# A change to a kernel

A Trainium2 kernel in Tile. Each change is traced through the code before it is run; then its result is given, and at the end why.

## The inputs

From the reference program:

~~~python
D_MODEL = 1024
BATCH = 1
SEQ = 512
DEPTH = 2
D_SSD = D_MODEL
SSD_HEADDIM = 64
SSD_HEADS = D_SSD // SSD_HEADDIM
SSD_GROUPS = 4
SSD_HPG = SSD_HEADS // SSD_GROUPS
D_STATE = 128
SSD_CONV = 4
CHUNK = 128
D_FOX = D_MODEL
FOX_HEADDIM = 64
FOX_HEADS = D_FOX // FOX_HEADDIM
Q_BLOCK = 128
D_MIX = D_SSD + D_FOX
EVEN_SIZES = (D_MIX, D_SSD + 2 * SSD_GROUPS * D_STATE, SSD_HEADS, D_FOX, D_FOX, D_FOX, FOX_HEADS)
EVEN_IN = D_MIX + D_SSD + 2 * SSD_GROUPS * D_STATE + SSD_HEADS + 3 * D_FOX + FOX_HEADS
D_CONV = 2 * D_MODEL
CONV_WIDTH = 31
ODD_IN = 3 * D_CONV
N_EVEN = (DEPTH + 1) // 2
N_ODD = DEPTH // 2
EPS = 1e-6
kernel_name = "hybrid_ssd_fox_conformer_trunk"
_drawn_inputs = setup_inputs
def setup_inputs(seed: int = 0) -> dict:
    key = jax.random.key(seed)
    ks = jax.random.split(key, 20)
    f32 = jnp.float32
    def nrm(k, shape, scale):
        return jax.random.normal(k, shape, f32) * scale
    def gain(k, shape):
        return 1.0 + 0.02 * jax.random.normal(k, shape, f32)
    ne, no = N_EVEN, N_ODD
    x = jax.random.normal(ks[0], (BATCH, SEQ, D_MODEL), f32)
    dt0 = jnp.exp(jax.random.uniform(ks[5], (ne, SSD_HEADS), f32, minval=math.log(1e-3), maxval=math.log(1e-1)))
    e_dt_bias = dt0 + jnp.log(-jnp.expm1(-dt0))
    e_a_log = jnp.log(jax.random.uniform(ks[6], (ne, SSD_HEADS), f32, minval=1.0, maxval=16.0))
    return {
        "x": x,
        "e_norm_pre": gain(ks[1], (ne, D_MODEL)),
        "e_w_in": nrm(ks[2], (ne, D_MODEL, EVEN_IN), D_MODEL ** -0.5),
        "e_conv_w": nrm(ks[3], (ne, SSD_CONV, D_SSD + 2 * SSD_GROUPS * D_STATE), SSD_CONV ** -0.5),
        "e_conv_b": nrm(ks[4], (ne, D_SSD + 2 * SSD_GROUPS * D_STATE), 0.02),
        "e_dt_bias": e_dt_bias,
        "e_a_log": e_a_log,
        "e_d_skip": 1.0 + 0.1 * jax.random.normal(ks[7], (ne, SSD_HEADS), f32),
        "e_fgate_b": jax.random.uniform(ks[8], (ne, FOX_HEADS), f32, minval=1.0, maxval=6.0),
        "e_ssd_norm": gain(ks[9], (ne, D_SSD)),
        "e_w_out": nrm(ks[10], (ne, D_MIX, D_MODEL), D_MIX ** -0.5),
        "e_norm_post": gain(ks[11], (ne, D_MODEL)),
        "o_norm_pre": gain(ks[12], (no, D_MODEL)),
        "o_w_in": nrm(ks[13], (no, D_MODEL, ODD_IN), D_MODEL ** -0.5),
        "o_conv_w": nrm(ks[14], (no, CONV_WIDTH, D_CONV), CONV_WIDTH ** -0.5),
        "o_conv_b": nrm(ks[15], (no, D_CONV), 0.02),
        "o_ln_g": gain(ks[16], (no, D_CONV)),
        "o_ln_b": nrm(ks[17], (no, D_CONV), 0.02),
        "o_w_out": nrm(ks[18], (no, D_CONV, D_MODEL), D_CONV ** -0.5),
        "o_norm_post": gain(ks[19], (no, D_MODEL)),
    }
def setup_inputs(seed=0):
    import zlib
    import numpy as np
    out = dict(_drawn_inputs(seed))
    spreads = {}
    factors = {'e_ssd_norm': 3.458,
     'e_norm_post': 3.323,
     'o_norm_pre': 3.273,
     'o_ln_g': 14.768,
     'o_ln_b': 14.382,
     'o_norm_post': 17.001,
     'o_conv_b': 6.22}
    for name, (base, spread) in spreads.items():
        noise = np.random.default_rng([zlib.crc32(name.encode()), seed]).standard_normal(out[name].shape)
        drawn = base * np.exp(spread * noise) if base else spread * noise
        out[name] = __import__('jax').numpy.asarray(drawn.astype(out[name].dtype))
    for name, factor in factors.items():
        out[name] = (out[name] * factor).astype(out[name].dtype)
    return out
~~~

## The kernel

This version passes the check below. Parts that the changes do not touch are left out, as marked.

~~~python
from contextlib import ExitStack
import concourse.bass as bass
import concourse.tile as tile
from concourse import mybir
from concourse.masks import make_identity
from concourse._compat import with_exitstack
F32 = mybir.dt.float32
F32R = mybir.dt.float32r
BF16 = mybir.dt.bfloat16
AF = mybir.ActivationFunctionType
ALU = mybir.AluOpType
AX = mybir.AxisListType
P = 128
S = 512
D = 1024
NB = S // P
KT = D // P
EPS = 1e-6
NEG = -1e30
C_Z = 0
C_ZF = 1024
C_XS = 2048
C_B = 3072
C_C = 3584
C_DT = 4096
C_Q = 4112
C_K = 5136
C_V = 6160
C_F = 7184
# ... lines 30 to 36 left out
):
    nc = tc.nc
    V, G, A, T = nc.vector, nc.gpsimd, nc.scalar, nc.tensor
    x, out = x[0], out[0]
    e_w_in, e_w_out, o_w_in, o_w_out = e_w_in[0], e_w_out[0], o_w_in[0], o_w_out[0]
    cp = ctx.enter_context(tc.tile_pool(name="const", bufs=1))
    rp = ctx.enter_context(tc.tile_pool(name="raw", bufs=3))
    ep = ctx.enter_context(tc.tile_pool(name="early", bufs=3))
    eh = ctx.enter_context(tc.tile_pool(name="earlyh", bufs=1))
    qp = ctx.enter_context(tc.tile_pool(name="q", bufs=7))
    tp = ctx.enter_context(tc.tile_pool(name="t", bufs=54))
    hp = ctx.enter_context(tc.tile_pool(name="spill", bufs=8, space=bass.MemoryType.DRAM))
    lop = ctx.enter_context(tc.tile_pool(name="los", bufs=64, space=bass.MemoryType.DRAM))
    sp = ctx.enter_context(tc.tile_pool(name="small", bufs=8))
    pp = ctx.enter_context(tc.tile_pool(name="psum", bufs=8, space=bass.MemoryType.PSUM))
    ctx.enter_context(tc.manual_schedule(engines={mybir.EngineType.PE}))
    HP = 601
    LA = 6
    LB = 5
    LC = 3
    NZ = [1,2]
    GLO = [3, 11]
    uid = [0]
    def nm(s):
        uid[0] += 1
        return f"{s}_{uid[0]}"
    def t2(s, dt=F32):
        return tp.tile([P, S], dt, tag="t", name=nm(s))
    def q8(s, shape, dt=F32R):
        return qp.tile([P] + shape, dt, tag="q", name=nm(s))
    def bank(s):
        return pp.tile([P, S], F32, tag="b", name=nm(s))
    def col(s, n=1, dt=F32, parts=P):
        return sp.tile([parts, n], dt, tag=f"c{n}", name=nm(s))
    def f32(t):
        return t.bitcast(F32)
    last_table = [None]
    def act(*a, **kw):
        if last_table[0] is None:
            i = A.activation(*a, **kw)
        else:
            with tc.issue_after(last_table[0]):
                i = A.activation(*a, **kw)
        last_table[0] = i.ins
        return i
    now = [0.0]
    def mm(o, l, r, start, stop):
        T.matmul(o, l, r, start=start, stop=stop, skip_group_check=True)
        now[0] += max(o.shape[-1] / 2400 + 0.014, 0.11)
    def tr(o, i, e):
        T.transpose(o, i, e)
        now[0] += 0.09
    def mm3(o, lh, ll, rh, rl, start, stop):
        mm(o, lh, rh, start, False)
        mm(o, lh, rl, False, False)
        mm(o, ll, rh, False, stop)
    def tok(b):
        return slice(b * P, (b + 1) * P)
    def split(hi, lo, src, hi_eng, lo_eng):
        hi_eng(hi, src)
        lo_eng.tensor_tensor(lo, src, f32(hi), ALU.subtract)
    def hilo(src, n=S, eng=None, s="hl", cast=None):
        h, l = t2(s + "h", F32R)[:, :n], t2(s + "l", F32R)[:, :n]
        split(h, l, src, cast or A.copy, eng or V)
        return h, l
    def load2(src, eng):
        ts = [t2("x") for _ in range(2)]
        for i in range(2):
            eng.dma_start(ts[i], src[:, i * S : (i + 1) * S])
        return ts
    def spill(t, s):
        d = hp.tile([P, S], F32, tag="h", name=nm(s))
        nc.sync.dma_start(d, t)
        return d
    def unspill(d, s):
        t = t2(s)
        nc.sync.dma_start(t, d)
        return t
    last_load, last_cast = [None], [None]
    evacs, act_last = [], [None]
    def evacuated(i):
        evacs.append((state["run"], i.ins))
    def cast(hi, src):
        done = [i for n, i in evacs if n <= state["split"] - 3]
        if state["split"] >= JO1 and act_last[0] is not None:
            done = act_last
        if done:
            with tc.issue_after(done[-1]):
                last_cast[0] = A.copy(hi, src).ins
        else:
            last_cast[0] = A.copy(hi, src).ins
    def wload(w, r0, nk, c0, n):
        raw = rp.tile([P, 1024], F32, tag="wr", name=nm("wr"))
        last_load[0] = nc.sync.dma_start(raw[:, : nk * n].rearrange("p (k f) -> p k f", k=nk),
                                         w[r0 : r0 + nk * P, c0 : c0 + n].rearrange("(k p) f -> p k f", p=P)).ins
        return raw
    def wtiles(small):
        if small:
            return [[t2("ws", F32R) for _ in range(2)] for _ in range(2)]
        q = q8("w", [2, 1024])
        return [[q[:, 0, :]], [q[:, 1, :]]]
    def lo_load(hl, lo):
        n = 1024 // len(hl[1])
        for i, t in enumerate(hl[1]):
            nc.sync.dma_start(f32(t), lo[:, i * n : (i + 1) * n])
# ... lines 142 to 156 left out
    def lo_ahead(js):
        def load(j):
            w, r0, nk, c0, n = j.spec
            t = ep.tile([P, 1024], F32, tag="e", name=nm("pre"))
            with tc.issue_after(last_load[0]):
                nc.sync.dma_start(t.rearrange("p (k f) -> p k f", k=nk),
                                  w[r0 : r0 + nk * P, c0 : c0 + n].rearrange("(k p) f -> p k f", p=P))
            return t
        def sub(t):
            h = eh.tile([P, 1024], F32R, tag="eh", name=nm("prh"))
            for i in range(2):
                sl = slice(i * S, i * S + S)
                with tc.issue_after(last_cast[0]):
                    A.copy(h[:, sl], t[:, sl])
                V.tensor_tensor(t.bitcast(F32R)[:, sl], t[:, sl], f32(h)[:, sl], ALU.subtract)
        def store(j, t):
            j.lo = lop.tile([P, 1024], F32, tag="lo", name=nm("lo"))
            nc.sync.dma_start(j.lo, t)
# ... lines 175 to 188 left out
        def __init__(self, w, r0, nk, c0, n, run, eng=None):
            self.spec, self.run, self.make = (w, r0, nk, c0, n), run, None if w is not None else eng
            self.lo = None
            jobs.append(self)
            self.eng = eng or (V if len(jobs) % 2 else G)
            self.small = False
            if w is not None and eng is V and len(jobs) % 16 in GLO:
                self.eng = G
    def load_to(n):
        while state["loaded"] < min(n, len(jobs)):
            j = jobs[state["loaded"]]
            state["loaded"] += 1
            if j.make:
                continue
            j.raw = wload(*j.spec)
            if j.lo is not None:
                j.hl = wtiles(j.small)
                lo_load(j.hl, j.lo)
    def split_to(n):
        while state["split"] < min(n, len(jobs)):
            load_to(state["split"] + 1)
            j = jobs[state["split"]]
            with tc.high_priority(offset=100):
                j.w = j.make() if j.make else wsplit(j)
            state["split"] += 1
        load_to(n + 2)
    def chunks():
        i = state["run"]
        split_to(i + 1)
        first = True
        for _ in jobs[i].run(*jobs[i].w):
            if first:
                split_to(i + 1 + ahead.get(i, 2))
                first = False
            yield
        state["run"] = i + 1
    early = iter(())
    done = {}
    class Steps:
        def __init__(self):
            self.todo = []
            self.credit = 0.0
            self.until = 0
        def add(self, name, fn, *needs, pe=True):
            self.todo.append((name, fn, needs, pe))
        def at(self, s):
            if any(n not in done for n, _ in s[2]):
                return None
            return max([0.0] + [done[n] + d for n, d in s[2]])
        def go(self, s):
            self.todo.remove(s)
            s[1]()
            done[s[0]] = now[0]
        def step(self):
            while True:
                s = next((s for s in self.todo if self.at(s) is not None and self.at(s) <= now[0]), None)
                if s is None:
                    return False
                self.go(s)
                if s[3]:
                    return True
        def others(self):
            while True:
                s = next((s for s in self.todo if not s[3] and self.at(s) is not None and self.at(s) <= now[0]), None)
                if s is None:
                    return
                self.go(s)
        def chunk(self):
            self.others()
            left = 8 * (self.until - state["run"])
            self.credit += sum(s[3] for s in self.todo) / max(left, 8)
            while self.credit >= 1.0:
                self.credit = self.credit - 1.0 if self.step() else 0.99
                if self.credit == 0.99:
                    break
        def rest(self):
            while self.todo:
                if not self.step():
                    s = min((s for s in self.todo if self.at(s) is not None), key=self.at)
                    now[0] = max(now[0], self.at(s))
    def run(n, after=None):
        for _ in range(n):
            for c, _ in enumerate(chunks()):
                if after is not None:
                    after()
                i = state["run"]
                if 5 <= i < 13 or 26 <= i < J1 - 2:
                    if (8 * i + c) % (7 if i >= 26 else 8) == 0:
                        next(early, None)
    mark = {}
    def rstd_of(ss, n, pre=None):
        v = col("var", ss.shape[-1])
        if pre is None:
            V.tensor_scalar(v, ss, 1.0 / n, EPS, ALU.mult, ALU.add)
        else:
            V.scalar_tensor_tensor(v, ss, 1.0 / n, pre, ALU.mult, ALU.add)
        r = col("rstd", ss.shape[-1])
        mark["rstd"] = G.tensor_tensor(r, v, mhalf.to_broadcast([P, ss.shape[-1]]), ALU.pow).ins
        return r
    def sumsq(src, dst=None):
        ss = col("ss") if dst is None else dst
        n = src.shape[-1]
        junk = t2("junk") if n <= S else q8("junk", [D], F32)
        mark["sq"] = A.activation(junk[:, :n], src, AF.Square, accum_out=ss).ins
        return ss
    def part_var(ss, n):
        p = col("pre")
        V.tensor_scalar(p, ss, 1.0 / n, EPS, ALU.mult, ALU.add)
        return p
    def scaled(dst, xs):
        pre = part_var(sumsq(xs[0]), D)
        r = rstd_of(sumsq(xs[1]), D, pre)
        for t, u in zip(xs, dst):
            mark["scale"] = V.tensor_scalar(u, t, r, None, ALU.mult).ins
    def to_uT(uh, ul, half, us, g0, rows_first=False):
        def transposes(kp, b):
            for j in range(2):
                k = 2 * kp + j
                tr(pbs[kp][:, j * 256 + b * P : j * 256 + (b + 1) * P],
                   us[b][k // 4][:, k % 4 * P : (k % 4 + 1) * P], ident)
        pbs = {}
        if rows_first:
# ... lines 311 to 313 left out
        for kp in range(KT // 2):
# ... lines 315 to 327 left out
            for j in range(2):
                k = 2 * kp + j
                src = pb[:, j * 256 : (j + 1) * 256]
                g = g0[:, k : k + 1]
                V.scalar_tensor_tensor(ul[k][:, sl], src, g, f32(uh[k])[:, sl], ALU.mult, ALU.subtract)
    xq = [q8("x", [2, D], F32) for _ in range(2)]
    xb = [xq[b // 2][:, b % 2, :] for b in range(NB)]
    v1 = cp.tile([88, P], F32, name="v1")
    v2 = cp.tile([64, P], F32, name="v2")
    for i in range(2):
        nc.sync.dma_start(xb[0][:, i * S : (i + 1) * S], x[tok(0), i * S : (i + 1) * S])
    A.dma_start(v1[0:8, :], e_norm_pre[0].rearrange("(t p) -> t p", p=P))
    for i in range(2):
        nc.sync.dma_start(xb[1][:, i * S : (i + 1) * S], x[tok(1), i * S : (i + 1) * S])
    ident = cp.tile([P, P], F32, name="ident")
    make_identity(nc, ident)
    mhalf = cp.tile([P, 1], F32, name="mhalf")
    G.memset(mhalf, -0.5)
    A.activation(col("warm"), mhalf, AF.Square)
    ones = cp.tile([P, P], F32, name="ones")
    G.memset(ones, 1.0)
    mrow = t2("mrow")[:, :P]
    G.memset(mrow, 0.0)
    G.affine_select(out=mrow, in_=mrow, compare_op=ALU.is_ge, fill=NEG, base=0,
                    pattern=[[-1, P]], channel_multiplier=1)
    maskT = cp.tile([P, P], F32, name="maskT")
    G.memset(maskT, 0.0)
    G.affine_select(out=maskT, in_=maskT, compare_op=ALU.is_ge, fill=NEG, base=0,
                    pattern=[[1, P]], channel_multiplier=-1)
    identb = cp.tile([P, P], BF16, name="identb")
    V.tensor_copy(identb, ident)
    maskq = cp.tile([P, P], BF16, name="maskq")
    V.tensor_copy(maskq, mrow)
    raw = t2("wdt")
    G.memset(raw[:, : KT * 48], 0.0)
    keep, stk = t2("keep")[:48, :], t2("stk")
    G.memset(keep, 1.0)
    G.memset(keep[0:16, :].rearrange("p (c l) -> p c l", l=P)[:, :, 0:1], 0.0)
    G.memset(stk, 0.0)
    r3 = raw[:, : KT * 48].rearrange("p (k f) -> p k f", k=KT)
    c0 = cp.tile([P, 8], F32, name="c0")
    pb = bank("pv")
    tr(pb[:, :8], v1[0:8, :], ident[:8, :8])
    V.tensor_copy(c0, pb[:, :8])
    ROWS = [(e_conv_b[0], 16), (e_ssd_norm[0], 8), (o_norm_pre[0], 8),
            (o_conv_b[0], 16), (o_ln_g[0], 16), (o_ln_b[0], 16)]
    o_cb, o_gssd, o_gpre1, o_cb1, o_lng, o_lnb = 8, 24, 32, 40, 56, 72
    dsk = cp.tile([P, 16], F32, name="dsk")
    bcol = cp.tile([48, 1], F32, name="bcol")
    scol = cp.tile([48, 1], F32, name="scol")
    kcol = cp.tile([48, 1], F32, name="kcol")
    alog = cp.tile([16, 1], F32, name="alog")
    c1 = cp.tile([P, 88], F32, name="c1")
    c2 = cp.tile([P, 64], F32, name="c2")
    cw = cp.tile([P, 496], F32, name="cw")
    def load_columns():
# ... lines 384 to 386 left out
        G.memset(kcol, -1.0)
        nc.sync.dma_start(bcol[0:16, :], e_dt_bias[0].rearrange("(h o) -> h o", o=1))
        nc.sync.dma_start(bcol[32:48, :], e_fgate_b[0].rearrange("(h o) -> h o", o=1))
        nc.sync.dma_start(alog, e_a_log[0].rearrange("(h o) -> h o", o=1))
        nc.sync.dma_start(v2, e_conv_w[0].rearrange("k (t p) -> (k t) p", p=P))
        at = 8
        for src, n in ROWS:
            nc.sync.dma_start(v1[at : at + n, :], src.rearrange("(t p) -> t p", p=P))
            at += n
        nc.sync.dma_start(dsk, e_d_skip[0].partition_broadcast(P))
    def columns():
        pb = bank("pv")
        tr(pb[:, :88], v1, ident[:88, :88])
        tr(pb[:, 128:192], v2, ident[:64, :64])
        V.tensor_copy(c1, pb[:, :88])
        V.tensor_copy(c2, pb[:, 128:192])
    cvc = {}
    def conv_columns_load():
        v3 = cvc["v"] = t2("v3")
        nc.sync.dma_start(v3[:124, :].rearrange("p (a c) -> p a c", a=4),
                          o_conv_w[0].rearrange("k (t c) -> (k t) c", c=P).rearrange("(a p) c -> p a c", p=124))
    def conv_columns():
        v3 = cvc["v"]
        pb = bank("cw")
        for a in range(4):
            tr(pb[:, a * 124 : (a + 1) * 124], v3[:124, a * P : (a + 1) * P], ident[:124, :124])
        V.tensor_copy(cw, pb[:, :496])
        bm = col("bm")
        V.tensor_reduce(bm, c1[:, o_cb1 : o_cb1 + 16], AX.X, ALU.add)
        pb = bank("bm")
        mm(pb[:, 0:1], ones, bm, True, True)
        bs = col("bs")
        V.tensor_scalar(bs, pb[:, 0:1], -1.0 / 2048, None, ALU.mult)
# ... lines 420 to 422 left out
    def fm_chunks(pb, m, wh, wl, uh, ul, sl=slice(0, S)):
        for k in range(KT):
            mm3(pb[:m, sl], wh(k), wl(k), uh[k][:, sl], ul[k][:, sl], k == 0, k == KT - 1)
            yield
    def fm_job(w, c0, evac, uh, ul, eng=None):
        def go(wh, wl):
            pb = bank("m")
            yield from fm_chunks(pb, P, wh, wl, uh, ul)
            evac(pb)
        return Job(w, 0, KT, c0, P, go, eng)
    bcx, zs, yT, oT, vv, qk = {}, {}, {}, {}, {}, {}
    def conv4(pb, ti):
        acc = t2("cv")
        w = [c2[:, k * 16 + ti : k * 16 + ti + 1] for k in range(4)]
        with tc.high_priority(offset=HP):
            A.activation(acc, pb, AF.Identity, bias=c1[:, o_cb + ti : o_cb + ti + 1], scale=w[3])
            for s in range(1, 4):
                V.scalar_tensor_tensor(acc[:, s:], pb[:, : S - s], w[3 - s], acc[:, s:], ALU.mult, ALU.add)
        return acc
    BASE = {"B": (C_B, 8), "C": (C_C, 12), "x": (C_XS, 0)}
    def xbc(kind, i):
        base, t0 = BASE[kind]
        def evac(pb):
            bcx[kind, i] = conv4(pb, t0 + i)
            done[kind, i] = now[0]
        return fm_job(e_w_in, base + i * P, evac, uh, ul)
    def z_ssd(ch):
        pbs = []
        def go(k2, wh, wl):
            if k2 == 0:
                pbs.extend(bank("tm") for _ in range(NB))
            for b in range(NB):
                for j in range(2):
                    k = 2 * k2 + j
                    mm(pbs[b], uh[k][:, tok(b)], wh(j), k == 0, False)
                    mm(pbs[b], uh[k][:, tok(b)], wl(j), False, False)
                    mm(pbs[b], ul[k][:, tok(b)], wh(j), False, k == KT - 1)
                    if k == KT - 1:
                        if b == 0:
                            zs[ch] = q8("zs", [NB, S], F32)
                        A.copy(zs[ch][:, b, :], pbs[b])
                        if b == NB - 1:
                            done["z", ch] = now[0]
# ... lines 466 to 468 left out
    def v_proj(ch):
        pbs = []
        def go(k4, wh, wl):
            if k4 == 0:
                pbs.extend(bank("tm") for _ in range(2))
            for b2 in range(2):
              for j in range(4):
                k = 4 * k4 + j
                for b in (2 * b2, 2 * b2 + 1):
                    o = pbs[b // 2][:, b % 2 * 256 : b % 2 * 256 + 256]
                    mm(o, uh[k][:, tok(b)], wh(j), k == 0 and b % 2 == 0, False)
                    mm(o, uh[k][:, tok(b)], wl(j), False, False)
                    mm(o, ul[k][:, tok(b)], wh(j), False, k == KT - 1)
# ... lines 482 to 495 left out
    def z_fox(j):
        def evac(pb):
            oT[j] = t2("zf")
            A.copy(oT[j], pb)
            done["zf", j] = now[0]
        fm_job(e_w_in, C_ZF + j * P, evac, uh, ul)
    def qk_proj(j):
        def evac_q(pq):
            for s in range(2):
                h = 2 * j + s
                src = slice(64 * s, 64 * s + 64)
                QS, QX = t2("QS", F32R), t2("QX", F32R)
                A.mul(QS[0:64, :], pq[src, :], 0.125)
                V.scalar_tensor_tensor(QS[64:128, :], pq[src, :], 0.125, f32(QS)[0:64, :], ALU.mult, ALU.subtract)
                V.tensor_copy(QX[0:64, :], f32(QS)[0:64, :])
                G.memset(f32(QX)[64:68, :], 1.0)
                nc.sync.dma_start(f32(QX)[66:68, :], f32(chl)[32 + h : 33 + h, :, :])
                qk["q", h] = (QS, QX)
                done["q", h] = now[0]
        def evac_k(pk):
            for s in range(2):
                h = 2 * j + s
                src = slice(64 * s, 64 * s + 64)
                KS, KX = t2("KS", F32R), t2("KX", F32R)
                A.copy(KS[0:64, :], pk[src, :])
                V.tensor_tensor(KX[0:64, :], pk[src, :], f32(KS)[0:64, :], ALU.subtract)
                V.tensor_copy(KS[64:128, :], f32(KS)[0:64, :])
                G.memset(f32(KX)[64:68, :], 1.0)
                nc.sync.dma_start(f32(KX)[64:66, :], f32(chl)[64 + h : 65 + h, :, :])
                qk["k", h] = (KS, KX)
                done["k", h] = now[0]
        fm_job(e_w_in, C_Q + j * P, evac_q, uh, ul)
        fm_job(e_w_in, C_K + j * P, evac_k, uh, ul)
    RES = 10
# ... lines 530 to 533 left out
        def need(i, k):
            fn = stages[i][0]
            while at[i] < min(k + 1, nk):
                r = fn(at[i])
                if i == len(stages) - 1:
                    hl[at[i]] = r
                at[i] += 1
        def lead_in():
            most = max(lead for _, lead in stages)
            for k in range(most):
                for i, (_, lead) in enumerate(stages):
                    need(i, k + lead - most)
        def step(pb, b, k, wh, wl):
            h, l = hl[k]
            mm(pb, h[:, tok(b)], wh, k == 0, False)
            mm(pb, h[:, tok(b)], wl, False, False)
            mm(pb, l[:, tok(b)], wh, False, k == nk - 1)
# ... lines 551 to 597 left out
        def finish(b):
            ss = sumsq(pb1[b])
            r = rstd_of(ss, D, s0[b])
            y1 = [o0[b], t2("y1")]
            V.tensor_tensor(y1[1], pb1[b], gpost[1], ALU.mult)
            for f in range(2):
                V.scalar_tensor_tensor(y1[f], y1[f], r, xr[b][f], ALU.mult, ALU.add)
            done(b, y1)
# ... lines 606 to 632 left out
    def resid0(b):
        return load2(x[tok(b), :], nc.sync)
    def done0(b, y1):
        x1.append([spill(t, "x1") for t in y1])
        u = [t2("u") for _ in range(2)]
        scaled(u, y1)
        us1.append(u)
    def start1():
        for k in range(KT):
            uh1[k], ul1[k] = t2("uh1", F32R), t2("ul1", F32R)
        to_uT(uh1, ul1, 0, us1[0:2], c1[:, o_gpre1 : o_gpre1 + 8])
    JO = len(jobs)
# ... lines 645 to 647 left out
    NT = 16
    acc, hs, part, pv, sz = {}, {}, {}, {}, {}
    sums = []
    NPS = [0] * 8
    NPT = [10] * 7 + [9]
    NPE = [0] * 7 + [4]
    PACE_DVE = 1.03
    PACE_POOL = 0.45
    LEAD = 8
    MAN1 = False
    NSMALL = 4
    ENG1 = V
    def val_job(j):
        def evac(pb):
            pv[j] = pb
        fm_job(o_w_in, j * P, evac, uh1, ul1, ENG1)
    def gate_job(j):
        def evac(pb):
            glu(j, pv.pop(j), pb)
        fm_job(o_w_in, 2048 + j * P, evac, uh1, ul1, ENG1)
    def glu(j, pv, pg):
        with tc.high_priority(offset=HP):
            sg = t2("sg")
            evacuated(act(sg, pg, AF.Sigmoid))
        def product():
            hs[j] = t2("h1")
            V.tensor_tensor(hs[j], pv, sg, ALU.mult)
            hs["t", j] = clock[0]
# ... lines 676 to 683 left out
    HALVES = ((0, 256), (256, S))
    def glu_half(j, half, pv, pg):
        sl = slice(*HALVES[half])
        if half == 0:
            hs["sg", j] = t2("sg")
            hs["h", j] = t2("h1")
        sg, h = hs["sg", j], hs["h", j]
        act(sg[:, sl], pg[:, sl], AF.Sigmoid)
        V.tensor_tensor(h[:, sl], pv[:, sl], sg[:, sl], ALU.mult)
        hs["at", j, half] = clock[0]
        if half == 1:
            hs[j] = h
    def z_job(j):
        def evac(pb):
            if j >= 8:
                sz[j] = t2("sz")
            else:
                if j % 4 == 0:
                    sz["q"] = q8("sz", [4, S], F32)
                sz[j] = sz["q"][:, j % 4, :]
            evacuated(act(sz[j], pb, AF.Silu) if NT - 1 in hs else A.copy(sz[j], pb))
        fm_job(o_w_in, 4096 + j * P, evac, uh1, ul1, ENG1)
    def w31(k, j):
        return cw[:, k * 16 + j : k * 16 + j + 1]
    clock = [0]
    later = []
    def defer(n, fn):
        later.append((clock[0] + n, fn))
    def tap_job(j):
        n = NPE[j // 2]
        def diagonals():
            ts = []
            for i in range(n):
                if i % 4 == 0:
                    ts.append(t2("dg"))
                A.activation(ts[-1][:, tok(i % 4)], ident, AF.Copy, scale=w31(29 - i, j))
            return [ts]
        def go(ts):
            a = pacc[j] = bank("acc")
            for i in range(n):
                s = i + 1
                mm(a[:, s:], ts[i // 4][:, tok(i % 4)], hs[j][:, : S - s], i == 0, i == n - 1)
                yield
            pacc["t", j] = clock[0]
# ... lines 728 to 732 left out
        def prod(i):
            if i < n * len(js):
                j, s = js[i % len(js)], s0 + i // len(js)
                prs[i] = t2("prod")
                A.activation(prs[i][:, s:], hs[j][:, : S - s], AF.Copy, scale=w31(30 - s, j))
# ... lines 738 to 770 left out
                def prod(i):
                    if i < n:
                        s = 1 + i
                        c = max(lo, s)
                        prs[i] = t2("prod")
                        A.activation(prs[i][:, c:hi], h[:, c - s : hi - s], AF.Copy, scale=w31(30 - s, j))
# ... lines 777 to 790 left out
    def pool_stream():
        yield from pool_halves((0, 1))
        for j in range(2, NT):
            while j not in hs or clock[0] < hs["t", j] + (3 if j > 1 else 0):
                yield
            yield from pool_adds((j,), 1 + NPE[j // 2], NPT[j // 2] - 1, False)
    def take(j):
        while not part.get(j) or clock[0] < part[j][0][1] + 4:
            yield False
        return part[j].pop(0)[0]
# ... lines 801 to 864 left out
    def tap():
        for _ in range(2):
            turn[0] ^= 1
            if next(lanes[turn[0]], False):
                return True
        return False
    credit = [0.0, 0.0]
    def tick():
        clock[0] += 1
        while later and later[0][0] <= clock[0]:
            later.pop(0)[1]()
        credit[0] += PACE_DVE
        credit[1] += PACE_POOL
        while credit[0] >= 1:
            credit[0] = credit[0] - 1 if tap() else 0
        while credit[1] >= 1:
            credit[1] -= 1
            next(pool, None)
# ... lines 883 to 897 left out
    st = {}
    def stats1():
# ... lines 900 to 911 left out
        for i, c in enumerate((mq, rs)):
            dm = st["d", i] = t2("dm")
            for b in range(NB):
                V.tensor_scalar(dm[:, tok(b)], ident, c[:, b : b + 1], None, ALU.mult)
    def stats2():
        for i, n in enumerate(("mu", "rs")):
            st[n] = bank(n)
            for b in range(NB):
                mm(st[n][:, tok(b)], ones, st["d", i][:, tok(b)], True, True)
    act1 = {}
    def lnorm(j):
        t = acc.pop(j)
        V.tensor_tensor(t, t, st["mu"], ALU.subtract)
        V.tensor_tensor(t, t, st["rs"], ALU.mult)
        act1[j] = t2("s")
        act(act1[j], t, AF.Silu, bias=c1[:, o_lnb + j : o_lnb + j + 1], scale=c1[:, o_lng + j : o_lng + j + 1])
    def lgate(j):
        G.tensor_tensor(act1[j], act1[j], sz[j], ALU.mult)
    def lparts(j):
        def high(h, src):
            act_last[0] = A.copy(h, src).ins
        return hilo(act1.pop(j), cast=high)
    def done1(b, y1):
        for f in range(2):
            nc.sync.dma_start(out[tok(b), f * S : (f + 1) * S], y1[f])
    out_proj(o_w_out, [(lnorm, LA), (lgate, LB), (lparts, LC)],
             NT, gpost1, lambda b: [unspill(d, "x1") for d in x1[b]], done1, {})
# ... lines 939 to 941 left out
    def dt_parts():
        for t in dhl:
            G.memset(f32(t), 0.0)
        for i, t in enumerate(dhl):
            d4 = t.rearrange("p (k f) -> p k f", k=4)
            s4 = raw[:, i * 192 : i * 192 + 192].rearrange("p (k f) -> p k f", k=4)
            A.copy(d4[:, :, 0:48], s4)
            V.tensor_tensor(d4[:, :, 64:112], s4, f32(d4[:, :, 0:48]), ALU.subtract)
    def dt_chunks(sl):
        for k in range(KT):
            w = dhl[k // 4][:, k % 4 * P : k % 4 * P + 112]
            mm(first[0][:112, sl], w, uh[k][:, sl], k == 0, False)
            mm(first[0][:48, sl], w[:, :48], ul[k][:, sl], False, k == KT - 1)
            yield
    us = [[xb[b][:, :S], xb[b][:, S:]] for b in range(NB)]
    load_to(1)
    nc.sync.dma_start(r3[:, :, 0:16], e_w_in[:, C_DT : C_DT + 16].rearrange("(k p) f -> p k f", p=P))
    nc.sync.dma_start(r3[:, :, 32:48], e_w_in[:, C_F : C_F + 16].rearrange("(k p) f -> p k f", p=P))
    for b in range(2):
        scaled(us[b], us[b])
    for b in range(2, 4):
        nc.sync.dma_start(xb[b], x[tok(b), :])
        if b == 2:
            load_to(2)
    load_columns()
    jobs[0].eng, jobs[1].eng = V, V
    with tc.issue_after(mark["sq"]), tc.issue_after(mark["rstd"]), tc.issue_after(mark["scale"]):
        split_to(1)
    to_uT(uh, ul, 0, us[0:2], c0, True)
    dt_parts()
    for b in range(2, 4):
        scaled(us[b], us[b])
        with tc.issue_after(mark["sq"]):
            split_to(b)
    ws = [None] + [jobs[i].w for i in range(3)]
    def together(js, half):
        sl = slice(half * 256, half * 256 + 256)
        gens = [fm_chunks(first[i], P, *ws[i], uh, ul, sl) if i else dt_chunks(sl) for i in js]
        for _ in zip(*gens):
            pass
        for g in gens:
            for _ in g:
                pass
# ... lines 985 to 996 left out
    def row(s, dt=F32):
        return t2(s, dt)[:48, :]
    with tc.high_priority(offset=HP):
# ... lines 1000 to 1004 left out
        e = row("e")
        act(e, ab, AF.Exp, scale=-1.0)
        acol = cp.tile([16, 1], F32, name="acol")
        act(acol, alog, AF.Exp)
        V.tensor_scalar(kcol[0:16, :], acol, -1.0, None, ALU.mult)
        u1 = row("u1")
        V.tensor_scalar(u1, e, 1.0, None, ALU.add)
        ln = row("ln")
        act(ln, u1, AF.Ln)
        ru = row("ru")
        act(ru, ln, AF.Exp, scale=-1.0)
        d1 = row("d1")
        V.tensor_scalar(d1, u1, 1.0, None, ALU.subtract)
        V.tensor_tensor(d1, e, d1, ALU.subtract)
        V.tensor_tensor(d1, d1, ru, ALU.mult)
        V.tensor_tensor(ln, ln, d1, ALU.add)
        spl = row("spl")
        V.scalar_tensor_tensor(spl, v, 0.0, ln, ALU.max, ALU.add)
        lnd = row("lnd")
        V.tensor_scalar(lnd[0:16, :], spl[0:16, :], 1e-37, None, ALU.max)
        act(lnd[0:16, :], lnd[0:16, :], AF.Ln)
        da = row("da")
        V.tensor_scalar(da, spl, kcol, None, ALU.mult)
        cs = row("cs")
        V.tensor_tensor_scan(cs, keep, da, 0.0, ALU.mult, ALU.add)
        V.tensor_tensor(stk[32:48, :], lnd[0:16, :], cs[0:16, :], ALU.subtract)
        ee = row("ee")
        for c in range(NB):
            act(ee[0:16, tok(c)], cs[0:16, tok(c)], AF.Exp, bias=cs[0:16, (c + 1) * P - 1 : (c + 1) * P], scale=-1.0)
        V.tensor_tensor(stk[0:16, :], spl[0:16, :], ee[0:16, :], ALU.mult)
        act(stk[96:112, :], cs[0:16, :], AF.Exp)
    chl = cp.tile([80, 2, S], F32R, name="chl")
    csh, csl = chl[:, 0, :], chl[:, 1, :]
    A.copy(csh[0:48, :], cs)
    V.tensor_tensor(csl[0:48, :], cs, f32(csh)[0:48, :], ALU.subtract)
    V.tensor_scalar(chl[64:80], f32(chl)[32:48], -1.0, None, ALU.mult)
    cs2 = cp.tile([P, S], F32R, name="cs2")
    sel2 = cp.tile([P, 16], F32R, name="sel2")
    G.memset(f32(cs2), 0.0)
    V.tensor_copy(cs2[0:16, :], f32(csh)[0:16, :])
    V.tensor_copy(cs2[32:48, :], f32(csl)[0:16, :])
    V.tensor_tensor(sel2, ident[:, 0:16], ident[:, 32:48], ALU.add)
    tk = cp.tile([P, NB, P], F32, name="tk")
    cdec = cp.tile([P, 16, NB], F32, name="cdec")
    dg = sp.tile([16, 16, NB], F32, tag="dg", name="dg", bufs=1)
    cse = cs[0:16, :].rearrange("p (c l) -> p c l", l=P)[:, :, P - 1]
    V.tensor_tensor(dg, ident[0:16, 0:16].unsqueeze(2).to_broadcast([16, 16, NB]),
                    cse.unsqueeze(1).to_broadcast([16, 16, NB]), ALU.mult)
    for i, (kind, k) in enumerate((("B", 0), ("C", 0), ("x", 0))):
        bcx[kind, k] = conv4(first[1 + i], BASE[kind][1] + k)
        done[kind, k] = now[0]
    done["dt"] = now[0]
    def decay_chain():
        pb = bank("tk")
        for c in range(NB):
            tr(pb[:, tok(c)], stk[:, tok(c)], ident)
        V.tensor_copy(tk, pb.rearrange("p (c f) -> p c f", c=NB))
        pb = bank("cd")
        mm(pb[:, :64], ones[0:16, :], dg.rearrange("p h c -> p (h c)"), True, True)
        act(cdec.rearrange("p h c -> p (h c)"), pb[:, :64], AF.Exp)
    def v4(t):
        return t.rearrange("p (c h d) -> p c h d", c=2, h=4)
    def h4(t):
        return t.rearrange("p (h d) -> p h d", h=4)
    def q256(t, c):
        return t[c // 2][:, c % 2 * 256 : c % 2 * 256 + 256]
    SG = {}
    DL = [2, 7, 4, 11, 4, 9, 4, 9, 9, 3, 3, 9]
    def silus(g):
        st = SG[g] = {}
        Bf, Cf = bcx.pop(("B", g)), bcx.pop(("C", g))
        st["x"] = [bcx.pop(("x", 2 * g + i)) for i in range(2)]
        for t in (Bf, Cf, *st["x"]):
            act(t, t, AF.Silu)
        if g < 2:
            act(zs[g], zs[g], AF.Silu)
        st["Bf"], st["Cf"] = Bf, Cf
    def bc_parts(g):
        st = SG[g]
        eng = G if g else V
        st["B"] = hilo(st["Bf"], eng=eng)
        st["C"] = hilo(st.pop("Cf"), eng=eng)
    def x_tokens(g, i):
        def hb(q, c0):
            ap = tk[:, c0 : c0 + 2, q * 32 + 4 * g : q * 32 + 4 * g + 4]
            return ap.unsqueeze(3).to_broadcast([P, 2, 4, 64])
        st = SG[g]
        st["hb"] = hb
        pb = bank("xt")
        for j in range(2):
            for f in range(2):
                tr(pb[:, j * 256 + f * P : j * 256 + (f + 1) * P], st["x"][f][:, tok(2 * i + j)], ident)
        with tc.high_priority(offset=HP):
            xd = [t2("xd", F32R) for _ in range(2)]
            src = pb.rearrange("p (c h f) -> p c h f", c=2, h=4)
            parts = [t.rearrange("p (h t f) -> p h t f", h=4, t=2) for t in xd]
            for c, t in enumerate(parts):
                A.copy(t[:, :, 0, :], src[:, c])
            for c, t in enumerate(parts):
                V.tensor_tensor(t[:, :, 1, :], src[:, c], f32(t[:, :, 0, :]), ALU.subtract)
            st.setdefault("xd", []).extend(xd)
            a = t2("xe")
            V.tensor_tensor(v4(a), v4(pb), hb(0, 2 * i), ALU.mult)
            y = t2("y")
            db = dsk[:, 4 * g : 4 * g + 4].unsqueeze(1).unsqueeze(3).to_broadcast([P, 2, 4, 64])
            V.tensor_tensor(v4(y), v4(pb), db, ALU.mult)
        st.setdefault("xe", []).append(a)
        st.setdefault("y", []).append(y)
        if i == 1:
            del st["x"]
    def xe_parts(g, i):
        xe = SG[g]["xe"]
        xe[i] = hilo(xe[i], eng=G)
    def b_tokens(g):
        Bf = SG[g].pop("Bf")
        pb = bank("Bt")
        for c in range(3):
            tr(pb[:, tok(c)], Bf[:, tok(c)], ident)
        with tc.high_priority(offset=HP):
            SG[g]["Bt"] = hilo(pb[:, :384], 384)
    def cbT(g):
        st = SG[g]
        cb = bank("cb")
        for c in range(NB):
            mm3(cb[:, tok(c)], st["B"][0][:, tok(c)], st["B"][1][:, tok(c)], st["C"][0][:, tok(c)], st["C"][1][:, tok(c)], True, True)
        st["cb"] = t2("cbs")
        with tc.high_priority(offset=HP):
            A.copy(st["cb"], cb)
    def states(g):
        S_ = SG[g]
        st = [bank("st") for _ in range(2)]
        Bth, Btl = S_["Bt"]
        for c in range(3):
            eh, el = [q256([p[i] for p in S_["xe"]], c) for i in range(2)]
            mm3(q256(st, c), Bth[:, tok(c)], Btl[:, tok(c)], eh, el, True, True)
        with tc.high_priority(offset=HP):
            H = S_["H"] = [t2("H") for _ in range(2)]
            for c in range(3):
                h = q256(H, c)
                if c == 0:
                    A.copy(h, q256(st, 0))
                else:
                    dec = cdec[:, 4 * g : 4 * g + 4, c].unsqueeze(2).to_broadcast([P, 4, 64])
                    V.tensor_tensor(h4(h), h4(q256(H, c - 1)), dec, ALU.mult)
                    V.tensor_tensor(h, h, q256(st, c), ALU.add)
    def state_parts(g):
        H = SG[g]["H"]
        r = []
        with tc.high_priority(offset=HP):
            for i, w in enumerate((512, 256)):
                r.append(hilo(H[i][:, :w], w))
        SG[g]["H"] = [p[0] for p in r], [p[1] for p in r]
    def yoff(g):
        st = SG[g]
        y = st["y"]
        Ch, Cl = st["C"]
        HH, HL = st.pop("H")
        yo = [bank("yo") for _ in range(2)]
        for c in range(1, NB):
            mm3(q256(yo, c), Ch[:, tok(c)], Cl[:, tok(c)], q256(HH, c - 1), q256(HL, c - 1), True, True)
        t = t2("yo")
        eb = tk[:, 1, 96 + 4 * g : 96 + 4 * g + 4].unsqueeze(2).to_broadcast([P, 4, 64])
        V.tensor_tensor(h4(t[:, 256:]), h4(yo[0][:, 256:]), eb, ALU.mult)
        V.tensor_tensor(y[0][:, 256:], y[0][:, 256:], t[:, 256:], ALU.add)
        t = t2("yo")
        V.tensor_tensor(v4(t), v4(yo[1]), st["hb"](3, 2), ALU.mult)
        V.tensor_tensor(y[1], y[1], t, ALU.add)
    ms = {}
    def seg(h):
        bc = bank("bc")
        mm(bc, sel2[:, h : h + 1].to_broadcast([P, P]), cs2, True, True)
        s = t2("seg")
        for c in range(NB):
          with tc.high_priority(offset=HP):
            V.scalar_tensor_tensor(s[:, tok(c)], bc[:, tok(c)], tk[:, c, 32 + h : 33 + h], maskT, ALU.add, ALU.add)
        act(s, s, AF.Exp)
        ms[h] = s
    def mprod(h):
        s = ms[h]
        V.tensor_tensor(s, s, SG[h // 4]["cb"], ALU.mult)
        ms[h] = hilo(s)
    def ydiag(h):
        st = SG[h // 4]
        hh = h % 4
        if h % 2 == 0:
            st["yd"] = [bank("yd") for _ in range(2)]
        mh, ml = ms.pop(h)
        for c in range(NB):
            o = q256(st["yd"], c)[:, h % 2 * P : h % 2 * P + P]
            x = st["xd"][c][:, hh * P : hh * P + P]
            mm(o, mh[:, tok(c)], x, True, False)
            mm(o[:, :64], ml[:, tok(c)], x[:, :64], False, True)
    def yadd(g, pair):
        y, yd = SG[g]["y"], SG[g]["yd"]
        with tc.high_priority(offset=HP):
            for i in range(2):
                ys = y[i].rearrange("p (c h f) -> p c h f", c=2, h=4)[:, :, 2 * pair : 2 * pair + 2, :]
                parts = yd[i].rearrange("p (c h t f) -> p c h t f", c=2, h=2, t=2)
                for t in range(2):
                    V.tensor_tensor(ys, ys, parts[:, :, :, t, :], ALU.add)
    def gate(g):
        with tc.high_priority(offset=HP):
            st = SG[g]
            y = st["y"]
            for i in range(2):
                ys = y[i].rearrange("p (c f) -> p c f", c=2)
                V.tensor_tensor(ys, ys, zs[g // 2][:, 2 * i : 2 * i + 2, g % 2 * 256 : g % 2 * 256 + 256], ALU.mult)
    def gate_sums(g):
        with tc.high_priority(offset=HP):
            y = SG[g]["y"]
            ss = col("ss", 4)
            for c in range(NB):
                sumsq(q256(y, c), ss[:, c : c + 1])
            SG[g]["r"] = rstd_of(ss, 256)
    def gate_scale(g):
        with tc.high_priority(offset=HP):
            y, r = SG[g]["y"], SG[g]["r"]
            for c in range(NB):
                V.tensor_scalar(q256(y, c), q256(y, c), r[:, c : c + 1], None, ALU.mult)
    def to_yT(g, f):
        y = SG[g]["y"]
        pb = bank("yT")
        for c in range(NB):
            tr(pb[:, tok(c)], q256(y, c)[:, f * P : (f + 1) * P], ident)
        k = 2 * g + f
        yT[k] = t2("yT")
        with tc.high_priority(offset=HP):
          A.activation(yT[k], pb, AF.Copy, scale=c1[:, o_gssd + k : o_gssd + k + 1])
        if f == 1:
            del SG[g]
    def fox_silus(a):
        for j in range(4 * a, 4 * a + 4):
            act(oT[j], oT[j], AF.Silu)
    def ssd(steps):
        add = steps.add
        add("tk", decay_chain, ("dt", 24))
        for g in range(4):
            need = [(("B", g), 1), (("C", g), 1), (("x", 2 * g), 1), (("x", 2 * g + 1), 1)]
# ... lines 1243 to 1246 left out
            for i in range(2):
                add(("xt", g, i), lambda g=g, i=i: x_tokens(g, i), *([(("xt", g, 0), 0)] if i else [(("silu", g), DL[1]), ("tk", 3)]))
                add(("xep", g, i), lambda g=g, i=i: xe_parts(g, i), (("xt", g, i), DL[2]), pe=False)
            add(("Bt", g), lambda g=g: b_tokens(g), (("silu", g), DL[1]))
            add(("cb", g), lambda g=g: cbT(g), (("bcp", g), DL[3]))
            for h in range(4 * g, 4 * g + 4):
                need = [(("cb", g), 1)]
                if h > 3:
                    need.append((("yd", h - 4), 0))
# ... lines 1256 to 1275 left out
    def attention(steps):
        pr, ph, pl = {}, {}, {}
        osum = [None]
        def sa(h, i):
            QS, QX = qk["q", h]
            KS, KX = qk["k", h]
            L = P * (i + 1)
            qs = tok(i)
            ps = bank("s")
            mm(ps[:, :L], QS[:, qs], KS[:, :L], True, False)
            mm(ps[:, :L], QX[0:68, qs], KX[0:68, :L], False, False)
            mm(ps[:, L - P : L], identb, maskq, False, True)
            with tc.high_priority(offset=HP):
                nmx = col("nmx")
                V.tensor_reduce(nmx, ps[:, :L], AX.X, ALU.max, negate=True)
                p = pr[h, i] = t2("pr")
                rs = col("rs")
                act(p[:, :L], ps[:, :L], AF.Exp, bias=nmx, accum_out=rs)
                ri = col("ri")
                V.reciprocal(ri, rs)
# ... lines 1296 to 1298 left out
        def sb(h, i):
            if i == 0:
                ph[h], pl[h] = q8("ph", [NB, S]), q8("pl", [NB, S])
            p = pr.pop((h, i))
            pb = bank("pT")
            for kb in range(i + 1):
                tr(pb[:, tok(kb)], p[:, tok(kb)], ident)
            src = pb.rearrange("p (k q) -> p k q", k=NB)[:, : i + 1, :]
            with tc.high_priority(offset=HP):
                split(ph[h][:, : i + 1, tok(i)], pl[h][:, : i + 1, tok(i)], src, A.copy, V)
        def sc(h):
# ... lines 1310 to 1323 left out
        add = steps.add
# ... lines 1325 to 1397 left out
_INS = ["x", "e_norm_pre", "e_w_in", "e_conv_w", "e_conv_b", "e_dt_bias", "e_a_log", "e_d_skip", "e_fgate_b",
        "e_ssd_norm", "e_w_out", "e_norm_post", "o_norm_pre", "o_w_in", "o_conv_w", "o_conv_b", "o_ln_g",
        "o_ln_b", "o_w_out", "o_norm_post"]
_OUTS = [((1, 512, 1024), "float32")]
def kernel(**inputs):
# ... lines 1403 to 1409 left out
    for name in _INS:
        a = _np.ascontiguousarray(inputs[name])
        arrays[f"in_{name}_dram"] = a
        args.append(nc.dram_tensor(f"in_{name}_dram", a.shape, _mybir.dt.from_np(a.dtype), kind="ExternalInput").ap())
    for i, (shape, dtype) in enumerate(_OUTS):
        dt = _mybir.dt.from_np(_np.dtype(dtype))
        args.append(nc.dram_tensor(f"out_{i}_dram", shape, dt, kind="ExternalOutput").ap())
# ... lines 1417 to 1422 left out
~~~

## The check

Each version is built for the chip and then run in the instruction-level simulator with its race detector on. The run must end, and the outputs must be finite and agree with the reference within bounds. A version can fail by a data race, a semaphore race, a deadlock, NaN or inf, wrong values, a read of memory that it has not written, or a refusal by the build. The simulator fills memory that was never written with NaN and refuses most reads of bytes that still belong to an earlier tile. Tile gives a tile its slot at its first write; tiles of one tag take their slots in the order in which the code first writes them, while other ready work may be reordered; a deadlock over slots is found when the kernel is built. The race detector takes semaphore waits and drains, with what follows from them, as order. Queue order serves between TensorE's matmuls and transposes, except in the row-tile case below; on another engine it does not order a compute instruction's write after an earlier compute instruction's read, whatever the distance. It also counts as data races, when nothing orders them, two engines on one PSUM bank and 32-partition quadrant, reads included; two matmuls from different row tiles of one tiling mode into one bank and quadrant; and two Pool instructions in which different Q7 cores both read or both write the same 16 partitions, the cores being counted from each operand's start partition. A wait on an engine's compute instruction covers its earlier compute instructions. Most reads of SBUF or PSUM bytes last written under another tensor's name are refused, padding included.

## Change 1, to the kernel above

~~~diff
--- before.py
+++ after.py
@@ -351,8 +351,8 @@
     G.affine_select(out=mrow, in_=mrow, compare_op=ALU.is_ge, fill=NEG, base=0,
                     pattern=[[-1, P]], channel_multiplier=1)
     maskT = cp.tile([P, P], F32, name="maskT")
-    G.memset(maskT, 0.0)
-    G.affine_select(out=maskT, in_=maskT, compare_op=ALU.is_ge, fill=NEG, base=0,
+    G.memset(maskT, 1.0)
+    G.affine_select(out=maskT, in_=maskT, compare_op=ALU.is_ge, fill=0.0, base=0,
                     pattern=[[1, P]], channel_multiplier=-1)
     identb = cp.tile([P, P], BF16, name="identb")
     V.tensor_copy(identb, ident)
@@ -1033,16 +1033,20 @@
             act(ee[0:16, tok(c)], cs[0:16, tok(c)], AF.Exp, bias=cs[0:16, (c + 1) * P - 1 : (c + 1) * P], scale=-1.0)
         V.tensor_tensor(stk[0:16, :], spl[0:16, :], ee[0:16, :], ALU.mult)
         act(stk[96:112, :], cs[0:16, :], AF.Exp)
-    chl = cp.tile([80, 2, S], F32R, name="chl")
+    chl = cp.tile([112, 2, S], F32R, name="chl")
     csh, csl = chl[:, 0, :], chl[:, 1, :]
     A.copy(csh[0:48, :], cs)
     V.tensor_tensor(csl[0:48, :], cs, f32(csh)[0:48, :], ALU.subtract)
     V.tensor_scalar(chl[64:80], f32(chl)[32:48], -1.0, None, ALU.mult)
+    A.copy(csh[96:112, :], stk[32:48, :])
+    V.tensor_tensor(csl[96:112, :], stk[32:48, :], f32(csh)[96:112, :], ALU.subtract)
     cs2 = cp.tile([P, S], F32R, name="cs2")
     sel2 = cp.tile([P, 16], F32R, name="sel2")
     G.memset(f32(cs2), 0.0)
     V.tensor_copy(cs2[0:16, :], f32(csh)[0:16, :])
     V.tensor_copy(cs2[32:48, :], f32(csl)[0:16, :])
+    i4 = [ident[64:72, 64 + 4 * i : 68 + 4 * i].unsqueeze(2).to_broadcast([8, 4, P]) for i in range(2)]
+    V.tensor_tensor(cs2[64:72, :].rearrange("p (c l) -> p c l", c=4), i4[0], i4[1], ALU.add)
     V.tensor_tensor(sel2, ident[:, 0:16], ident[:, 32:48], ALU.add)
     tk = cp.tile([P, NB, P], F32, name="tk")
     cdec = cp.tile([P, 16, NB], F32, name="cdec")
@@ -1084,6 +1088,12 @@
         eng = G if g else V
         st["B"] = hilo(st["Bf"], eng=eng)
         st["C"] = hilo(st.pop("Cf"), eng=eng)
+        sel = st["sel"] = t2("sel", F32R)
+        G.memset(f32(sel), 0.0)
+        A.copy(h4(sel[:48, :]), f32(sel2)[:48, 4 * g : 4 * g + 4].unsqueeze(2).to_broadcast([48, 4, P]))
+        for h in range(4):
+            r = 96 + 4 * g + h
+            nc.sync.dma_start(f32(sel)[64:72, h * P : h * P + P], f32(chl)[r : r + 1, :, :])
     def x_tokens(g, i):
         def hb(q, c0):
             ap = tk[:, c0 : c0 + 2, q * 32 + 4 * g : q * 32 + 4 * g + 4]
@@ -1129,7 +1139,8 @@
             mm3(cb[:, tok(c)], st["B"][0][:, tok(c)], st["B"][1][:, tok(c)], st["C"][0][:, tok(c)], st["C"][1][:, tok(c)], True, True)
         st["cb"] = t2("cbs")
         with tc.high_priority(offset=HP):
-            A.copy(st["cb"], cb)
+            V.tensor_tensor(st["cb"].rearrange("p (c l) -> p c l", c=4), cb.rearrange("p (c l) -> p c l", c=4),
+                            maskT.unsqueeze(1).to_broadcast([P, 4, P]), ALU.mult)
     def states(g):
         S_ = SG[g]
         st = [bank("st") for _ in range(2)]
@@ -1172,16 +1183,14 @@
     ms = {}
     def seg(h):
         bc = bank("bc")
-        mm(bc, sel2[:, h : h + 1].to_broadcast([P, P]), cs2, True, True)
+        mm(bc, SG[h // 4]["sel"][:, h % 4 * P : h % 4 * P + P], cs2, True, True)
         s = t2("seg")
-        for c in range(NB):
-          with tc.high_priority(offset=HP):
-            V.scalar_tensor_tensor(s[:, tok(c)], bc[:, tok(c)], tk[:, c, 32 + h : 33 + h], maskT, ALU.add, ALU.add)
-        act(s, s, AF.Exp)
+        with tc.high_priority(offset=HP):
+            act(s, bc, AF.Exp)
         ms[h] = s
     def mprod(h):
         s = ms[h]
-        V.tensor_tensor(s, s, SG[h // 4]["cb"], ALU.mult)
+        V.scalar_tensor_tensor(s, s, 3e38, SG[h // 4]["cb"], ALU.min, ALU.mult)
         ms[h] = hilo(s)
     def ydiag(h):
         st = SG[h // 4]
~~~

### Trace

1. Hunks in order.
- `maskT` becomes 1/0 instead of 0/NEG.
- `chl` grows to 112 partitions. ScalarE writes `csh[96:112]` and VectorE writes `csl[96:112]`, both from `stk[32:48]`.
- VectorE writes `cs2[64:72]` from two broadcasts of `ident[64:72]`.
- `bc_parts` gains a `t2("sel")` tile, a Pool memset, a ScalarE copy into `h4(sel[:48, :])` and four DMAs from `chl` into `sel[64:72]`.
- In `cbT`, a VectorE multiply by `maskT` replaces the ScalarE copy out of bank `cb`.
- `seg` takes `sel` as the stationary operand, drops four VectorE adds, and Exp reads bank `bc`.
- `mprod` becomes min with 3e38, then multiply.

2. What values does `cs2[64:72]` hold? `i4[0] = ident[64:72, 64:68]` is 1 at row 64+r, column c=r for r=0..3. `i4[1] = ident[64:72, 68:72]` is 1 at row 68+c. The sum puts ones over chunk c in rows 64+c and 68+c. Both inputs and the output start at partition 64. The earlier `G.memset(f32(cs2), 0.0)` is a write to the same tile, which Tile orders.

3. Does the DMA land in the matching layout? The source `f32(chl)[r : r + 1, :, :]` is one partition of 2×512 = 1024 elements, high part first. The destination `[64:72, h*P : h*P+P]` is 8×128 = 1024 elements. Row 64+c receives high chunk c and row 68+c receives low chunk c. For g=0, h=0, r=96, and for g=3, h=3, r=111, inside 112. Source and destination are both viewed through `f32`, so no cast is asked of the sync queue. Rows 96:112 are written by the two new instructions before the DMA reads them.

4. Does the matmul form the old exponent? `bc[p, t] = Σ_k sel[k, hP+p]·cs2[k, t]`. `h4(sel[:48, :])` is [48, 4, 128], and the source broadcast is [48, 4, 128]. `sel2[k, h]` is 1 at k=h and k=32+h, so rows 0:48 give csh[h,t] + csl[h,t]. Rows 64:72 give, for t in chunk c, hi[h, cP+p] + lo[h, cP+p] of `stk[32+h]`. The old scalar `tk[:, c, 32 + h]` was the same `lnd - cs` transposed. Rows 48:64 and 72:128 of `sel` are zeroed by the memset and those of `cs2` by its own. The exponent agrees, without the mask.

5. Can the unmasked Exp overflow? For t<p in a chunk, the exponent is cs[t] − cs[p] + ln dt[p], in which cs[t] − cs[p] is positive, because `da = spl * kcol` with `kcol = -exp(alog)` makes cs fall along the chunk.
- A is drawn from 1 to 16 and dt0 log-uniformly from 1e-3 to 0.1.
- The projection of a normalised row adds roughly unit-variance noise, so mean softplus is about 1.4 to 1.65 times dt0.
- For A=16, dt0=0.1 the 127-step sum is about 16×0.14×127 ≈ 285. For A=8, dt0=0.01 it is about 16.
- fp32 exp overflows above 88.7. With ln dt near −2.5, that needs A·dt0 above about 0.47.
- Per head, the chance is the integral over A from 4.7 to 16 of ln(0.1A/0.47)/4.6, divided by 15, about 0.12. Over 16 heads this gives 1 − 0.88^16 ≈ 0.87.

So `act(s, bc, AF.Exp)` probably writes +inf into masked positions of `s` for at least one head.

6. Does the inf reach the output? `mprod` computes `(s min 3e38) * cb`. min(+inf, 3e38) is 3e38. In `cbT`, `cb` was multiplied by `maskT`, whose `pattern=[[1, P]], channel_multiplier=-1` keeps 1 where t−p ≥ 0 and fills 0 elsewhere. 3e38×0 = 0 at every masked place. At kept places the exponent is at most ln dt, as before. `hilo(s)` therefore receives finite values equal to the old product. The inf exists only in tile `s` between the two instructions; whether the run stops on such an intermediate value is not shown by the printed lines, and the check names finite outputs. `maskT` has no other printed reader; `attention` uses `maskq`, and part of it is left out.

7. Are the partition starts of the new VectorE instructions legal? `V.tensor_tensor(csl[96:112, :], stk[32:48, :], f32(csh)[96:112, :], ALU.subtract)` has two SBUF inputs. `stk = t2("stk")` comes from the SBUF pool `tp` and the slice starts at partition 32. `chl` comes from `cp` and the slice starts at partition 96. The Trainium skill, "VectorE: DVE Perf Modes", says the compiler back end compares the start partitions of the SBUF inputs of `tensor_tensor` and refuses the instruction with NCC_IBIR297 when they differ. 32 differs from 96.

8. Does the passing code contain such an instruction, which would contradict step 7?
- `V.tensor_tensor(stk[32:48, :], lnd[0:16, :], cs[0:16, :], ...)` moves only the output; both inputs start at 0.
- `QS[64:128]` reads `pq[src]` from PSUM and one SBUF input at 0. `KX[0:64]` likewise.
- `V.tensor_scalar(chl[64:80], f32(chl)[32:48], ...)` has one input.
- `csl[0:48]` reads two inputs at 0.

None of the printed lines has two SBUF inputs at different starts, so the new line is the first. The same page also names it as the opening half of a hang pair with a later instruction whose second read shares quadrant 3. Tile makes such later instructions wait, so a deadlock is not the expected form; the refusal is.

9. Remaining operands. `A.copy(csh[96:112, :], stk[32:48, :])` has a single input and both starts are multiples of 32. The multiply in `cbT` reads one PSUM input and `maskT` from SBUF, both at partition 0, and VectorE is the only reader of bank `cb`. In `seg`, ScalarE is now the only reader of bank `bc`, after the single matmul with start and stop set. `mprod` reads `s` and `cb`, both at partition 0, with an immediate scalar.

10. Is `sel` present when `seg(h)` is traced? `seg` needs `("cb", g)`, and `cbT` needs `("bcp", g)`, so `bc_parts(g)` has set `st["sel"]`; the add of `seg` itself lies in the left-out part of `ssd`. The memset, copy and DMAs touch one tile and Tile orders them before the matmul. Each `sel` holds one more of the 54 `t` slots from `bc_parts` to the last `seg` of its group. The peak use of that pool cannot be formed from the printed lines, so a slot deadlock is possible but not shown. `chl` keeps 4096 bytes per partition.

11. Weighing. The arithmetic matches the old version, with the masked overflow closed at the output by the min in `mprod`. The mismatched input partitions of the `csl[96:112]` subtract are certain on every schedule and are met in the build, before any simulation. An intermediate inf in `seg` comes second, being likely in the data but met only at run time. A slot deadlock is third and unproven. The forecast is a refusal by the build.

Verdict before the run: the build refuses it (chance of passing: 12 in 100).

### Result

The version produced NaN or inf.

~~~text
NonfiniteError: dt.float32@bc_166_986_set:[[512, 128], [1, 512]]_acted has 1508 nonfinite elements, 2.301025390625%
~~~

## Trying a fix

Step 5 found the inf. The message counts 1508 nonfinite among 128×512 elements of `bc_166_986_set`, `acted`, so it is raised at `act(s, bc, AF.Exp)`. Step 6's min in `mprod` comes too late. A repair must bound the exponent before Exp; one VectorE min does.

~~~diff
--- before.py
+++ after.py
@@ -1187,5 +1187,6 @@
         s = t2("seg")
         with tc.high_priority(offset=HP):
-            act(s, bc, AF.Exp)
+            V.tensor_scalar(s, bc, 80.0, None, ALU.min)
+            act(s, s, AF.Exp)
         ms[h] = s
     def mprod(h):
~~~

Exp now sees at most 80 and gives at most about 5.6e34, finite. Kept places have exponents of at most ln dt, far below 80, so they are unchanged; masked places meet zeros in `cb`. The min writes `s` itself, so no slot is added, and VectorE becomes the only reader of `bc`. The build was already passed. What remains is a race or value fault that the early stop hid. Chance of passing: 83 in 100.

The patched version passed the check.

The run confirms that the clamp stops the nonfinite result and that nothing behind it fails this check; the patched version was not run on a chip. It cures the fault by never forming the inf. It gives up part of the change: `seg` has one VectorE pass again, against four before, and Exp no longer reads `bc` directly. The `3e38` min in `mprod` is now idle and could go.

## Why change 1 failed

The deciding rule comes from the message: the simulator stops at a nonfinite activation result, even where later lines would cancel it. Before the change `maskT` added `NEG` ahead of Exp and protected it.

By the code, min then multiply by zero would have left the outputs right, so likely only the checker objects. The build accepted the `csl[96:112]` subtract, although the Trainium skill's "VectorE: DVE Perf Modes" says that the compiler back end refuses differing start partitions; the pass settles nothing there about the chip.

The trace in hindsight. Step 5's numbers hold on recount (285, 0.12 per head, 0.87 overall). Step 6 then set its finding aside: "whether the run stops on such an intermediate value is not shown by the printed lines, and the check names finite outputs". The check lists "NaN or inf" as a failure of its own and does not limit it to the outputs, so the unclamped Exp was enough to fail at about 87%.

Steps 7 and 11 took the refusal of the `csl[96:112]` subtract as settled. Step 11 was right that the mismatched input partitions "are certain on every schedule", but a refusal did not follow from that. They assumed that this build applies NCC_IBIR297; it did not refuse, and the patched version passes with the subtract in place. Step 8 held a warning sign: Tile makes later instructions wait behind such an instruction, which suggests that Tile accepts it, yet the step concluded "a deadlock is not the expected form; the refusal is". That should have lowered the refusal from the forecast to one possibility, with the inf weighed against it. The slot deadlock of step 10 did not occur.

To carry over. When a change moves a causal mask from before an Exp to after it, bound the exponent at the masked positions against 88.7 with the real input ranges. A clamp placed after the Exp does not help in this check, because the simulator stops at the activation that produces the inf.
